# A change to a kernel

A Trainium2 kernel in Tile for eight cores. Each change is traced through the code before it is run; then its result is given, and at the end why.

## The reference

~~~python
import math
import jax, jax.numpy as jnp
from jax import lax
import numpy as np
D_MODEL = 1024
BATCH = 1
SEQ = 512
DEPTH = 1
CHUNK = 64
N_META = 16
QBLK = 128
SB_HEADS = 8
SB_HEAD_DIM = D_MODEL // SB_HEADS
DF_HEADS = 8
DF_HEAD_DIM = D_MODEL // (2 * DF_HEADS)
SB_W = SB_HEADS * SB_HEAD_DIM
DF_QK_W = DF_HEADS * 2 * DF_HEAD_DIM
DF_V_W = DF_HEADS * 2 * DF_HEAD_DIM
IN_W = 3 * SB_W + 2 * DF_QK_W + DF_V_W
D_FF = -(-(8 * D_MODEL) // (3 * 256)) * 256
EPS = 1e-6
kernel_name = 'hybrid_stickbreak_diffattn_block'
def rmsnorm(x, g):
    xf = x.astype(jnp.float32)
    y = xf * lax.rsqrt(jnp.mean(xf * xf, axis=-1, keepdims=True) + EPS)
    return (y * g.astype(jnp.float32)).astype(x.dtype)
def stick_breaking_block(q, k, v, qpos, kpos):
    z = jnp.einsum('bhqd,bhkd->bhqk', q, k).astype(jnp.float32) * (SB_HEAD_DIM ** -0.5)
    causal = kpos[None, :] < qpos[:, None]
    u = jnp.where(causal, jax.nn.log_sigmoid(-z), 0.0)
    rest = lax.cumsum(u, axis=3, reverse=True) - u
    log_a = jax.nn.log_sigmoid(z) + rest
    a = jnp.where(causal, jnp.exp(log_a), 0.0)
    return jnp.einsum('bhqk,bhkd->bhqd', a.astype(v.dtype), v)
def diff_attn_block(q, k, v, lam, slopes, qpos, kpos, qcid, kcid):
    s = jnp.einsum('bhcqd,bhckd->bhcqk', q, k).astype(jnp.float32) * (DF_HEAD_DIM ** -0.5)
    dist = jnp.abs(qpos[:, None] - kpos[None, :]).astype(jnp.float32)
    bias = -slopes[:, None, None] * dist
    mask = kcid[None, :] <= qcid[:, None]
    s = jnp.where(mask, s + bias[None, :, None], -jnp.inf)
    p = jax.nn.softmax(s, axis=-1)
    w = p[:, :, 0] - lam * p[:, :, 1]
    return jnp.einsum('bhqk,bhkd->bhqd', w.astype(v.dtype), v)
def setup_float32(seed: int = 0) -> dict:
    key = jax.random.key(0)
    ks = jax.random.split(key, 20)
    f32 = jnp.float32
    nrm = lambda k, shape, scale: (jax.random.normal(k, shape, f32) * scale)
    gain = lambda k, shape: 1.0 + 0.05 * jax.random.normal(k, shape, f32)
    return {
        'x': jax.random.normal(ks[0], (BATCH, SEQ, D_MODEL), f32),
        'meta': nrm(ks[1], (N_META, D_MODEL), 1.0),
        'norm_mix_g': gain(ks[2], (DEPTH, D_MODEL)),
        'w_in': nrm(ks[3], (DEPTH, D_MODEL, IN_W), D_MODEL ** -0.5),
        'w_gate': nrm(ks[4], (DEPTH, D_MODEL, 2 * D_MODEL), D_MODEL ** -0.5),
        'b_gate': nrm(ks[5], (DEPTH, 2 * D_MODEL), 0.1),
        'lam_q1': nrm(ks[6], (DEPTH, DF_HEAD_DIM), 0.1),
        'lam_k1': nrm(ks[7], (DEPTH, DF_HEAD_DIM), 0.1),
        'lam_q2': nrm(ks[8], (DEPTH, DF_HEAD_DIM), 0.1),
        'lam_k2': nrm(ks[9], (DEPTH, DF_HEAD_DIM), 0.1),
        'subln_g': gain(ks[10], (DEPTH, 2 * DF_HEAD_DIM)),
        'w_br_sb': nrm(ks[11], (DEPTH, SB_W, D_MODEL), SB_W ** -0.5),
        'w_br_df': nrm(ks[12], (DEPTH, DF_V_W, D_MODEL), DF_V_W ** -0.5),
        'w_out': nrm(ks[13], (DEPTH, D_MODEL, D_MODEL), D_MODEL ** -0.5),
        'norm_ffn_g': gain(ks[14], (DEPTH, D_MODEL)),
        'w_ffn_gate': nrm(ks[15], (DEPTH, D_MODEL, D_FF), D_MODEL ** -0.5),
        'w_ffn_up': nrm(ks[16], (DEPTH, D_MODEL, D_FF), D_MODEL ** -0.5),
        'w_ffn_down': nrm(ks[17], (DEPTH, D_FF, D_MODEL), D_FF ** -0.5),
        'norm_final_g': gain(ks[18], (D_MODEL,)),
    }
def reference_float32(x, meta, norm_mix_g, w_in, w_gate, b_gate, lam_q1, lam_k1, lam_q2, lam_k2,
              subln_g, w_br_sb, w_br_df, w_out, norm_ffn_g, w_ffn_gate, w_ffn_up,
              w_ffn_down, norm_final_g):
    B, S, D = x.shape
    L = N_META + S
    L_pad = -(-L // QBLK) * QBLK
    h = jnp.concatenate([
        jnp.broadcast_to(meta[None].astype(x.dtype), (B, N_META, D)),
        x,
        jnp.zeros((B, L_pad - L, D), x.dtype)], axis=1)
    pos = jnp.arange(L_pad)
    cid = jnp.where(pos < N_META, 0, (pos - N_META) // CHUNK + 1)
    slopes = jnp.exp2(-8.0 * (jnp.arange(DF_HEADS) + 1) / DF_HEADS).astype(jnp.float32)
    splits = [SB_W, 2 * SB_W, 3 * SB_W, 3 * SB_W + DF_QK_W, 3 * SB_W + 2 * DF_QK_W]
    for l in range(DEPTH):
        lam_init = 0.8 - 0.6 * math.exp(-0.3 * l)
        xn = rmsnorm(h, norm_mix_g[l])
        proj = xn @ w_in[l]
        sb_q, sb_k, sb_v, df_q, df_k, df_v = jnp.split(proj, splits, axis=-1)
        to_heads = lambda t, nh, dh: t.reshape(B, L_pad, nh, dh).transpose(0, 2, 1, 3)
        sq = to_heads(sb_q, SB_HEADS, SB_HEAD_DIM)
        sk = to_heads(sb_k, SB_HEADS, SB_HEAD_DIM)
        sv = to_heads(sb_v, SB_HEADS, SB_HEAD_DIM)
        dq = df_q.reshape(B, L_pad, DF_HEADS, 2, DF_HEAD_DIM).transpose(0, 2, 3, 1, 4)
        dk = df_k.reshape(B, L_pad, DF_HEADS, 2, DF_HEAD_DIM).transpose(0, 2, 3, 1, 4)
        dv = to_heads(df_v, DF_HEADS, 2 * DF_HEAD_DIM)
        lam = (jnp.exp(jnp.sum(lam_q1[l].astype(jnp.float32) * lam_k1[l].astype(jnp.float32)))
               - jnp.exp(jnp.sum(lam_q2[l].astype(jnp.float32) * lam_k2[l].astype(jnp.float32)))
               + lam_init)
        sb_blocks = []
        df_blocks = []
        for i in range(L_pad // QBLK):
            q0 = i * QBLK
            qe = q0 + QBLK
            lk = min(qe + CHUNK, L_pad)
            sb_blocks.append(stick_breaking_block(
                sq[:, :, q0:qe], sk[:, :, :qe], sv[:, :, :qe], pos[q0:qe], pos[:qe]))
            df_blocks.append(diff_attn_block(
                dq[:, :, :, q0:qe], dk[:, :, :, :lk], dv[:, :, :lk], lam, slopes,
                pos[q0:qe], pos[:lk], cid[q0:qe], cid[:lk]))
        o_sb = jnp.concatenate(sb_blocks, axis=2).transpose(0, 2, 1, 3).reshape(B, L_pad, SB_W)
        o_df = jnp.concatenate(df_blocks, axis=2)
        o_df = (rmsnorm(o_df, subln_g[l]) * (1.0 - lam_init)).transpose(0, 2, 1, 3).reshape(B, L_pad, DF_V_W)
        y_sb = o_sb @ w_br_sb[l]
        y_df = o_df @ w_br_df[l]
        gates = jax.nn.sigmoid(xn @ w_gate[l] + b_gate[l]).reshape(B, L_pad, 2, D)
        merged = gates[:, :, 0] * y_sb + gates[:, :, 1] * y_df
        h = h + merged @ w_out[l]
        hn = rmsnorm(h, norm_ffn_g[l])
        h = h + (jax.nn.silu(hn @ w_ffn_gate[l]) * (hn @ w_ffn_up[l])) @ w_ffn_down[l]
    y = rmsnorm(h, norm_final_g)
    return y[:, N_META:N_META + S]
_drawn_inputs = setup_float32
def setup_float32(seed=0):
    import zlib
    import numpy as np
    out = dict(_drawn_inputs(seed))
    spreads = {}
    factors = {'lam_q1': 172.336, 'lam_k2': 200.0, 'lam_k1': 8.0}
    for name, (base, spread) in spreads.items():
        noise = np.random.default_rng([zlib.crc32(name.encode()), seed]).standard_normal(out[name].shape)
        drawn = base * np.exp(spread * noise) if base else spread * noise
        out[name] = __import__('jax').numpy.asarray(drawn.astype(out[name].dtype))
    for name, factor in factors.items():
        out[name] = (out[name] * factor).astype(out[name].dtype)
    return out
def setup_inputs():
    return {k: jnp.asarray(v).astype(jnp.bfloat16) for k, v in setup_float32(0).items()}
def reference(**inputs):
    out = reference_float32(**{k: v.astype(jnp.float32) for k, v in inputs.items()})
    return jax.tree.map(lambda v: v.astype(jnp.bfloat16), out)
~~~

## The kernel

This version passes the check below. Lines that stand in the diff are not repeated here, as marked.

~~~python
# ... lines 1 to 3 stand in the diff
BF = mybir.dt.bfloat16
F32 = mybir.dt.float32
AF = mybir.ActivationFunctionType
ALU = mybir.AluOpType
AX = mybir.AxisListType
ENG = mybir.EngineType
ALL = ("core_a", "core_b", "hbm")
NEG = -1.0e30
EPS = 1e-6
LNEXP = "natural_log_exp_and_others"
def input_shard_spec():
    return {
        "w_gate": (None, None, ALL),
        "b_gate": (None, ALL),
        "w_ffn_gate": (None, None, ALL),
        "w_ffn_up": (None, None, ALL),
        "w_ffn_down": (None, ALL, None),
    }
def kernel(tc, ins, outs):
    nc = tc.nc
    V, S, G, T, Y = nc.vector, nc.scalar, nc.gpsimd, nc.tensor, nc.sync
    pid = nc.partition_id()
    x, meta = ins["x"], ins["meta"]
    HB = [(0, 128), (128, 128), (256, 96)]
# ... lines 28 to 41 stand in the diff
        r_rs = cp.tile([128, 8, 64], F32, name="r_rs")
        r_dn = [cp.tile([128, 2, 512], BF, name=f"r_dn{i}") for i in range(4)]
        r_y = cp.tile([128, 8, 512], BF, name="r_y")
        xt = [cp.tile([128, 1024], BF, name=f"xt{i}") for i in range(5)]
        vecs = cp.tile([32, 128], BF, name="vecs")
        V.memset(vecs[:], 0.0)
        wv = cp.tile([128, 8, 256], BF, name="wv", tag="u1")
        wgt = cp.tile([128, 8, 256], BF, name="wgt", tag="u2")
        w_in = {n: cp.tile([128, 8, 128], BF, name=f"w_{n}") for n in ("qs", "ks", "qd", "kd")}
        lamv = cp.tile([128, 4, 64], BF, name="lamv")
        def load_in(dst, s):
            Y.dma_start(out=dst, in_=ins["w_in"][0, :, bass.ds(pid * 128 + s * 1024, 128)].rearrange("(k p) c -> p k c", p=128))
        def load_full(name, tagged=None):
            t = cp.tile([128, 8, 1024], BF, name=f"w_{name}")
            for q in range(4):
                Y.dma_start(out=t[:, 2 * q:2 * q + 2, :],
                            in_=ins[name][0, 256 * q:256 * q + 256, :].rearrange("(k p) c -> p k c", p=128))
            return t
        with tc.manual_schedule(engines={ENG.SP}):
            Y.dma_start(out=xt[0][16:128, :], in_=x[0, 0:112, :])
            Y.dma_start(out=xt[0][0:16, :], in_=meta[:, :])
            Y.dma_start(out=vecs[0:8, :], in_=ins["norm_mix_g"][0].rearrange("(k p) -> k p", p=128))
            Y.dma_start(out=xt[1][:], in_=x[0, 112:240, :])
            Y.dma_start(out=xt[2][:], in_=x[0, 240:368, :])
            Y.dma_start(out=xt[3][:], in_=x[0, 368:496, :])
            Y.dma_start(out=xt[4][0:16, :], in_=x[0, 496:512, :])
            load_in(w_in["ks"][:], 1)
            load_in(w_in["qs"][:], 0)
            load_in(w_in["qd"][:], 3)
            load_in(w_in["kd"][:], 4)
            load_in(wv[:, :, 0:128], 2)
            load_in(wv[:, :, 128:256], 5)
            Y.dma_start(out=vecs[8:16, :], in_=ins["norm_ffn_g"][0].rearrange("(k p) -> k p", p=128))
            Y.dma_start(out=vecs[16:18, :], in_=ins["b_gate"][0].rearrange("(k p) -> k p", p=128))
            Y.dma_start(out=vecs[18:19, :], in_=ins["subln_g"][:, :])
            for i, n in enumerate(("lam_q1", "lam_k1", "lam_q2", "lam_k2")):
                Y.dma_start(out=lamv[:, i, :], in_=ins[n][0:1, :].to_broadcast([128, 64]))
            Y.dma_start(out=wgt[:], in_=ins["w_gate"][0].rearrange("(k p) c -> p k c", p=128))
            xo = cp.tile([64, 1024], BF, name="xo")
            Y.dma_start(out=xo[:], in_=x[0, bass.ds(pid * 64, 64), :])
            gfin = cp.tile([32, 512], BF, name="gfin")
            for h in range(2):
                Y.dma_start(out=gfin[16 * h:16 * h + 16, :],
                            in_=ins["norm_final_g"][512 * h:512 * h + 512].unsqueeze(0).to_broadcast([16, 512]))
# ... lines 86 to 93 stand in the diff
        G.memset(onesf[:], 1.0)
        idf = cp.tile([128, 128], F32, name="idf")
        V.tensor_copy(idf[:], idb[:])
        epst = cp.tile([128, 1], F32, name="epst")
        V.memset(epst[:], EPS)
# ... lines 99 to 105 stand in the diff
        nones = cp.tile([128, 128], BF, name="nones")
        G.memset(nones[:], -1.0)
        ntri = cp.tile([128, 128], BF, name="ntri")
        G.affine_select(out=ntri[:], in_=nones[:], pattern=[[-1, 128]], compare_op=ALU.is_gt,
                        fill=0.0, base=0, channel_multiplier=1)
        zer = cp.tile([128, 144], BF, name="zer")
        G.memset(zer[:], 0.0)
        cmask = cp.tile([128, 144], BF, name="cmask")
        G.affine_select(out=cmask[:], in_=zer[:], pattern=[[1, 144]], compare_op=ALU.is_gt,
                        fill=NEG, base=0, channel_multiplier=-1)
        vv = cp.tile([128, 5, 256], BF, name="vv")
        G.memset(vv[:, 4, :], 0.0)
        ks = cp.tile([128, 640], BF, name="ks")
        G.memset(ks[:, 528:640], 0.0)
        stab = cp.tile([128, 8], F32, name="stab")
        for h in range(8):
            G.memset(stab[:, h:h + 1], 2.0 ** -(h + 1))
        slope = cp.tile([128, 1], F32, name="slope")
        G.tensor_copy(slope[:], stab[:, bass.ds(pid, 1)])
        qa = [cp.tile([128, 512], BF, name=f"qa{c}") for c in range(2)]
        ka = [cp.tile([128, 528], BF, name=f"ka{c}") for c in range(2)]
        G.memset(ka[0][64:128, :], 0.0)
        G.memset(ka[0][64:65, 256:512], 256.0)
        G.memset(ka[0][64:65, 512:528], 512.0)
        G.iota(ka[0][96:97, 0:512], pattern=[[0, 2], [1, 256]], base=0, channel_multiplier=0, allow_small_or_imprecise_dtypes=True)
        G.iota(ka[0][96:97, 512:528], pattern=[[1, 16]], base=0, channel_multiplier=0, allow_small_or_imprecise_dtypes=True)
        G.tensor_copy(ka[1][64:97, :], ka[0][64:97, :])
        for c in range(2):
            G.tensor_copy(qa[c][64:97, :], slope[64:97, 0:1].to_broadcast([33, 512]))
        dist = cp.tile([128, 128], F32, name="dist")
        G.iota(dist[:], pattern=[[1, 128]], base=0, channel_multiplier=-1, allow_small_or_imprecise_dtypes=True)
        G.tensor_scalar(dist[:], dist[:], 0.0, -2.0, op0=ALU.max, op1=ALU.mult)
        corr = cp.tile([128, 128], BF, name="corr")
        G.tensor_scalar(corr[:], dist[:], slope[:, 0:1], None, op0=ALU.mult)
        G.memset(corr[0:64, 64:128], NEG)
        onesb = cp.tile([128, 128], BF, name="onesb")
        G.memset(onesb[:], 1.0)
        G.memset(hbz[:], 0.0)
        G.memset(zsel[:], 0.0)
        emod = cp.tile([128, 16], F32, name="emod")
        G.tensor_copy(emod[:], idf[:, 0:16])
        for r in range(1, 8):
            G.tensor_tensor(out=emod[:], in0=emod[:], in1=idf[:, 16 * r:16 * r + 16], op=ALU.add)
        pair = cp.tile([32, 2, 16], F32, name="pair")
        for h in range(2):
            G.tensor_copy(zsel[:, h, 16 * h:16 * h + 16], emod[:])
            G.tensor_scalar(pair[:, h, :], emod[0:32, :], 2.0 ** -10, None, op0=ALU.mult)
        def rsqrt(out, in_, n):
            S.activation(out, in_, AF.Ln, bias=epst[0:n, 0:1])
# ... lines 155 to 162 stand in the diff
                cc.wait_inc(cc.sems[i], inc, acquire=[out])
            S.preload_act_table_set(LNEXP)
            xg = cp.tile([128, 8, 528], BF, name="xg", tag="u3")
            rstd = cp.tile([128, 5], F32, name="rstd")
            rbc = cp.tile([128, 528], F32, name="rbc")
# ... lines 168 to 176 stand in the diff
            def nrow(i):
                return 128 if i < 4 else 16
            def x_stage(i):
                n = nrow(i)
                pt = bank((128, 8, 128), BF)
                for k in range(8):
                    T.transpose(pt[:, k, 0:n], xt[i][0:n, 128 * k:128 * k + 128], idb[0:n, 0:n])
                V.tensor_tensor(out=xg[:, :, 128 * i:128 * i + n], in0=pt[:, :, 0:n],
                                in1=vtm[:].unsqueeze(2).to_broadcast([128, 8, n]), op=ALU.mult)
                junk = wp.tile([128, 1024], BF, name="junk", tag="junk")
                S.activation(junk[0:n, :], xt[i][0:n, :], AF.Square, scale=1.0 / 32, accum_out=ssq[0:n, i:i + 1])
            def v_stage(i):
                n = nrow(i)
                pvv = bank((128, 256))
                for k in range(8):
                    T.matmul(pvv[0:n, :], lhsT=xg[:, k, 128 * i:128 * i + n], rhs=wv[:, k, :],
                             start=k == 0, stop=k == 7)
                V.tensor_scalar(vv[0:n, i, :], pvv[0:n, :], rstd[0:n, i:i + 1], None, op0=ALU.mult)
            for i in range(5):
                x_stage(i)
            rsqrt(rstd[:], ssq[:], 128)
            dg = cp.tile([128, 5, 128], F32, name="dg", tag="s_dn3")
            V.tensor_tensor(out=dg[:], in0=idf[:].unsqueeze(1).to_broadcast([128, 5, 128]),
                            in1=rstd[:].unsqueeze(2).to_broadcast([128, 5, 128]), op=ALU.mult)
            def proj(w, lo_, n):
                p = bank()
                for k in range(8):
                    T.matmul(p[:, 0:n], lhsT=w[:, k, :], rhs=xg[:, k, lo_:lo_ + n], start=k == 0, stop=k == 7)
                return p
            qs = cp.tile([128, 512], BF, name="qs")
            pks = [proj(w_in["ks"], 264 * a, 264) for a in range(2)]
            pr = bank2()
            for i in range(5):
                n = nrow(i)
                T.matmul(pr[:, i // 4, 128 * (i % 4):128 * (i % 4) + n], lhsT=onesf[0:n, :], rhs=dg[0:n, i, 0:n], start=True, stop=True,
                         skip_group_check=True)
            S.copy(rbc[:, 0:512], pr[:, 0, :])
            S.copy(rbc[:, 512:528], pr[:, 1, 0:16])
            S.preload_act_table_set("softplus")
            pqs = proj(w_in["qs"], 16, 512)
            for a in range(2):
                V.tensor_tensor(out=ks[:, 264 * a:264 * a + 264], in0=pks[a][:, 0:264], in1=rbc[:, 264 * a:264 * a + 264], op=ALU.mult)
            V.scalar_tensor_tensor(out=qs[:], in0=pqs[:], scalar=128.0 ** -0.5, in1=rbc[:, 16:528], op0=ALU.mult, op1=ALU.mult)
            p = proj(w_in["qd"], 16, 512)
            for c in range(2):
                V.scalar_tensor_tensor(out=qa[c][0:64, :], in0=p[64 * c:64 * c + 64, :], scalar=0.125,
                                       in1=rbc[64 * c:64 * c + 64, 16:528], op0=ALU.mult, op1=ALU.mult)
            q0 = [0, 112, 240, 368, 496]
            zt0 = bank()
            zt12 = bank2()
            zt = [zt0[:], zt12[:, 0, :], zt12[:, 1, :]]
            place = [(0, 0), (1, 0), (2, 0), (2, 272), (1, 400)]
            spf = [cp.tile([128, 512], F32, name=f"spf{i}", tag=f"v{i}") for i in range(3)]
            spb = [cp.tile([128, 512], BF, name=f"spb{i}") for i in range(3)]
            la = [cp.tile([128, 512], F32, name=f"la{i}", tag=f"y{i}") for i in range(3)]
            aT = [cp.tile([128, 512], BF, name=f"aT{i}") for i in range(3)]
            width = [512, 416, 416]
            def zs(tiles, j, lo_=0):
                b, o = place[j]
                return tiles[b][:, o + lo_:o + 512 - q0[j]]
            for j in (1, 2, 3, 4, 0):
                n = 512 - q0[j]
                T.matmul(zs(zt, j), lhsT=ks[:, 128 * j:128 * j + 128], rhs=qs[:, q0[j]:512], start=j <= 2, stop=False, skip_group_check=True)
                b, o = place[j]
                m0, m = (16, 112) if j == 0 else (0, min(128, n))
                T.matmul(zt[b][:, o:o + m], lhsT=idb[:], rhs=cmask[:, m0:m0 + m], start=False, stop=True, skip_group_check=True)
            for b in (1, 2, 0):
                S.activation(spf[b][:, 0:width[b]], zt[b][:, 0:width[b]], AF.Softplus)
                V.tensor_copy(spb[b][:, 0:width[b]], spf[b][:, 0:width[b]])
            S.preload_act_table_set(LNEXP)
            for a in range(2):
                p = proj(w_in["kd"], 264 * a, 264)
                for c in range(2):
                    V.tensor_tensor(out=ka[c][0:64, 264 * a:264 * a + 264], in0=p[64 * c:64 * c + 64, 0:264],
                                    in1=rbc[64 * c:64 * c + 64, 264 * a:264 * a + 264], op=ALU.mult)
            T.transpose(pv[:], vecs[:], idb[0:32, 0:32])
            V.tensor_copy(vt[:], pv[:])
            gsub = cp.tile([128, 1], F32, name="gsub")
            V.tensor_scalar(gsub[:], vt[:, 18:19], 0.8, None, op0=ALU.mult)
            lsum = cp.tile([128, 2], F32, name="lsum")
            lj = wp.tile([128, 64], F32, name="lj")
            for c in range(2):
                V.scalar_tensor_tensor(out=lj[:], in0=lamv[:, 2 * c, :], scalar=1.0, in1=lamv[:, 2 * c + 1, :],
                                       op0=ALU.mult, op1=ALU.mult, accum_out=lsum[:, c:c + 1])
            lex = cp.tile([128, 2], F32, name="lex")
            S.activation(lex[:], lsum[:], AF.Exp)
            nlam = cp.tile([128, 1], F32, name="nlam")
            V.scalar_tensor_tensor(out=nlam[:], in0=lex[:, 1:2], scalar=-0.2, in1=lex[:, 0:1], op0=ALU.add, op1=ALU.subtract)
            s_df = cp.tile([128, 512], BF, name="s_df")
            st = [{} for _ in range(4)]
            def df_scores(i):
                n = 144 + 128 * i
                n1 = min(n, 512)
                d0 = n - 128
                dn = n1 - d0
                sc = bank2()
                rem = bank((128, 2, 16)) if i == 3 else None
                for c in range(2):
                    ql = qa[c][0:97, 128 * i:128 * i + 128]
                    T.matmul(sc[:, c, 0:n1], lhsT=ql, rhs=ka[c][0:97, 0:n1], start=True, stop=False, skip_group_check=True)
                    T.matmul(sc[:, c, d0:n1], lhsT=idb[:], rhs=corr[:, 0:dn], start=False, stop=True, skip_group_check=True)
# ... lines 278 to 284 stand in the diff
                    V.tensor_tensor(out=nmx[:, 0:2], in0=nmx[:, 0:2], in1=nmx[:, 2:4], op=ALU.min)
                st[i].update(n=n, n1=n1, sc=sc, rem=rem, nmx=nmx)
# ... lines 287 to 298 stand in the diff
                V.reciprocal(rd[:], den[:, 0:2])
                V.tensor_tensor(out=rd[:, 1:2], in0=rd[:, 1:2], in1=nlam[:], op=ALU.mult)
# ... lines 301 to 308 stand in the diff
                wT = wp.tile([128, 5, 128], BF, name="wT")
                pw = bank((128, 4, 128))
                pw2 = bank((128, 128)) if nt == 5 else None
                for t in range(nt):
                    m = 128 if t < nt - 1 else 16
                    dst = pw[0:m, t, :] if t < 4 else pw2[0:m, :]
                    for c in range(2):
# ... lines 316 to 322 stand in the diff
                nt, wT = s["nt"], s["wT"]
                pod = bank((128, 128))
                for t in range(nt):
                    m = 128 if t < nt - 1 else 16
                    T.matmul(pod[:], lhsT=wT[0:m, t, :], rhs=vv[0:m, t, 128:256], start=t == 0, stop=t == nt - 1)
                oss = wp.tile([128, 2], F32, name="oss")
                oj = wp.tile([128, 128], F32, name="oj")
                S.activation(oj[:], pod[:], AF.Square, scale=128.0 ** -0.5, accum_out=oss[:, 0:1])
                rsqrt(oss[:, 1:2], oss[:, 0:1], 128)
                on = wp.tile([128, 128], BF, name="on")
                V.tensor_scalar(on[:], pod[:], oss[:, 1:2], None, op0=ALU.mult)
                s.update(on=on)
            def df_fin(i):
                pot = bank((128, 128), BF)
                T.transpose(pot[:], st[i]["on"][:], idb[:])
                V.tensor_scalar(s_df[:, 128 * i:128 * i + 128], pot[:], gsub[:, 0:1], None, op0=ALU.mult)
            v_stage(0)
            df_scores(3)
            df_exp(3)
            for j in (1, 2, 3, 4, 0):
                for j2 in range(j, 5):
                    T.matmul(zs(zt, j, q0[j2] - q0[j]), lhsT=(ntri if j2 == j else nones)[:], rhs=zs(spb, j2),
                             start=False, stop=j2 == 4, skip_group_check=True)
            for b in (1, 2, 0):
                V.tensor_tensor(out=la[b][:, 0:width[b]], in0=zt[b][:, 0:width[b]], in1=spf[b][:, 0:width[b]], op=ALU.subtract)
                S.activation(aT[b][:, 0:width[b]], la[b][:, 0:width[b]], AF.Exp)
            v_stage(1)
# ... lines 350 to 419 stand in the diff
                    T.matmul(ph[:, m, :], lhsT=wo[:, k, 128 * m:128 * m + 128], rhs=mb[:, k, :], start=False, stop=False, skip_group_check=True)
            s_hn = [cp.tile([128, 4, 64], BF, name=f"s_hn{h}") for h in range(2)]
            hsq = cp.tile([128, 8, 64], BF, name="hsq")
            pss = bank((128, 64))
            for h in range(2):
                hs = slice(4 * h, 4 * h + 4)
                for m in range(4 * h, 4 * h + 4):
                    for k in range(4, 8):
                        T.matmul(ph[:, m, :], lhsT=wo[:, k, 128 * m:128 * m + 128], rhs=mb[:, k, :], start=False, stop=k == 7, skip_group_check=True)
# ... lines 429 to 436 stand in the diff
            with tc.issue_after(cc.last_trigger.ins):
                wfd = cp.tile([128, 3, 1024], BF, name="wfd")
                G.dma_start(out=wfd[:, 0:2, :], in_=ins["w_ffn_down"][0, 0:256, :].rearrange("(k p) c -> p k c", p=128))
                G.dma_start(out=wfd[0:96, 2, :], in_=ins["w_ffn_down"][0, 256:352, :])
# ... lines 441 to 455 stand in the diff
                    for k in range(4 * half, 4 * half + 4):
# ... lines 457 to 474 stand in the diff
                                in0=acc[b][1][0:m, :].rearrange("p (r i a) -> p r i a", r=8, a=16),
                                in1=sg[0:m, :].rearrange("p (r i a) -> p r i a", r=8, a=16), op=ALU.mult)
            S.preload_act_table_set(LNEXP)
            V.memset(ssf[:], 0.0)
# ... lines 479 to 494 stand in the diff
            pf = []
            def residual(i):
                pf.append(bank())
                for h in range(2):
                    for k in range(4):
                        T.matmul(pf[i][0:32, 128 * k:128 * k + 128], lhsT=hbz[:, h, k, i, :], rhs=idb[:],
                                 start=h == 0 and k == 0, stop=False, skip_group_check=True)
            def final_sum(i):
                p = pf[i][0:32, :]
                for h in range(2):
                    T.matmul(p, lhsT=zsel[:, h, :], rhs=r_dn[i][:, h, :], start=False, stop=h == 1, skip_group_check=True)
                fj = wp.tile([32, 512], BF, name="fj", tag="gt")
# ... lines 507 to 513 stand in the diff
                V.scalar_tensor_tensor(out=s_y[pr_, :], in0=pf[i][0:32, :], scalar=rf[:, 0:1], in1=gfin[:], op0=ALU.mult, op1=ALU.mult)
                send(10 + i, r_y[pr_, :, :], s_y[pr_, :], repeat="R p f -> S p R f")
                for h in range(2):
                    Y.dma_start(out=ov[i, h], in_=r_y[32 * i + 16 * h:32 * i + 16 * h + 16, :, :])
            down(0, (0, 1))
            down(1, (0, 1))
            down(0, (2,))
            exchange(0)
            down(1, (2,))
            exchange(1)
            down(2, (0, 1, 2))
            exchange(2)
            residual(0)
# ... lines 527 to 534 stand in the diff
~~~

## The check

Each version is built for the chip and then run in the instruction-level simulator with its race detector on. The run must end, and the outputs must be finite and agree with the reference within bounds. A version can fail by a data race, a semaphore race, a deadlock, NaN or inf, wrong values, a read of memory that it has not written, or a refusal by the build. The simulator fills memory that was never written with NaN and refuses most reads of bytes that still belong to an earlier tile. Tile gives a tile its slot at its first write; tiles of one tag take their slots in the order in which the code first writes them, while other ready work may be reordered; a deadlock over slots is found when the kernel is built.

## Change 1, to the kernel above

~~~diff
--- before.py
+++ after.py
@@ -1,3 +1,4 @@
+from contextlib import ExitStack
 import concourse.bass as bass
 from concourse import mybir
 from concourse.masks import make_identity
@@ -28,14 +29,15 @@
     with (
         tc.sbuf_pool(name="const", bufs=1) as cp,
         tc.sbuf_pool(name="work", bufs=2) as wp,
-        tc.psum_pool(name="ps", bufs=4) as pp,
-        tc.psum_pool(name="ps2", bufs=2) as pp2,
     ):
+        psum = ExitStack()
+        pp = psum.enter_context(tc.psum_pool(name="ps", bufs=4))
+        pp2 = psum.enter_context(tc.psum_pool(name="ps2", bufs=2))
         def bank(shape=(128, 512), dt=F32):
             return pp.tile(list(shape), dt, name="bank", tag="bank")
         def bank2(shape=(128, 2, 512), dt=F32):
             return pp2.tile(list(shape), dt, name="bank2", tag="bank2")
-        r_gate = cp.tile([128, 8, 2, 64], BF, name="r_gate")
+        r_gate = [cp.tile([128, 8, 64], BF, name=f"r_gate{j}") for j in range(2)]
         r_sb = cp.tile([128, 8, 64], BF, name="r_sb")
         r_df = cp.tile([128, 8, 64], BF, name="r_df")
         r_hn = [cp.tile([128, 8, 4, 64], BF, name=f"r_hn{h}") for h in range(2)]
@@ -86,8 +88,6 @@
             wbs = load_full("w_br_sb")
             wbd = load_full("w_br_df")
             wo = load_full("w_out")
-            wfg = cp.tile([128, 8, 352], BF, name="wfg")
-            Y.dma_start(out=wfg[:], in_=ins["w_ffn_gate"][0].rearrange("(k p) c -> p k c", p=128))
         idb = cp.tile([128, 128], BF, name="idb")
         make_identity(nc, idb[:])
         onesf = cp.tile([128, 128], F32, name="onesf")
@@ -99,7 +99,7 @@
         zsel = cp.tile([128, 2, 32], BF, name="zsel")
         hbz = cp.tile([128, 2, 4, 4, 32], BF, name="hbz")
         ssf = cp.tile([32, 4], F32, name="ssf")
-        junkb = cp.tile([128, 512], BF, name="junkb", tag="y0")
+        junkb = cp.tile([128, 512], BF, name="junkb")
         V.memset(junkb[:], 0.0)
         ssq = cp.tile([128, 5], F32, name="ssq")
         V.memset(ssq[:], 1.0)
@@ -155,8 +155,8 @@
             S.activation(out, out, AF.Exp, scale=-0.5)
         with tc.collective(
             replica_groups=[list(range(8))],
-            shared_outs=[t[:] for t in (r_gate, r_sb, r_df, *r_hn, r_rs, *r_dn, r_y)],
-            sems=14,
+            shared_outs=[t[:] for t in (*r_gate, r_sb, r_df, *r_hn, r_rs, *r_dn, r_y)],
+            sems=15,
         ) as cc, tc.manual_schedule(engines={ENG.PE, ENG.Activation}):
             def send(i, out, in_, **kw):
                 inc = cc.remote_dma_broadcast_einops(out, in_, remote_sem=cc.sems[i], **kw)
@@ -168,9 +168,11 @@
             vt = cp.tile([128, 32], F32, name="vt")
             gmix, gffn, bg = vt[:, 0:8], vt[:, 8:16], vt[:, 16:18]
             vtm = cp.tile([128, 8], F32, name="vtm")
-            pwarm = bank2()
-            for _ in range(6):
-                T.matmul(pwarm[:, 0, :], lhsT=junkb[:, 0:128], rhs=junkb[:], start=True, stop=True)
+            def warm(n):
+                pw_ = bank2()
+                for _ in range(n):
+                    T.matmul(pw_[:, 0, :], lhsT=junkb[:, 0:128], rhs=junkb[:], start=True, stop=True)
+            warm(5)
             pv = bank((128, 32), BF)
             T.transpose(pv[:, 0:8], vecs[0:8, :], idb[0:8, 0:8])
             V.tensor_copy(vtm[:], pv[:, 0:8])
@@ -278,7 +280,7 @@
                     if i == 3:
                         T.matmul(rem[:, c, :], lhsT=ql, rhs=ka[c][0:97, 512:528], start=True, stop=False, skip_group_check=True)
                         T.matmul(rem[:, c, :], lhsT=idb[:], rhs=corr[:, dn:128], start=False, stop=True, skip_group_check=True)
-                nmx = wp.tile([128, 4], F32, name="nmx")
+                nmx = wp.tile([128, 4], F32, name="nmx", bufs=4)
                 V.tensor_reduce(out=nmx[:, 0:2], in_=sc[:, :, 0:n1], axis=AX.X, op=ALU.max, negate=True)
                 if i == 3:
                     V.tensor_reduce(out=nmx[:, 2:4], in_=rem[:], axis=AX.X, op=ALU.max, negate=True)
@@ -287,12 +289,15 @@
             def df_exp(i):
                 s = st[i]
                 n1, nmx, rem, sc = s["n1"], s["nmx"], s["rem"], s["sc"]
-                pe = wp.tile([128, 2, 528], BF, name="pe", tag="pe")
-                den = wp.tile([128, 4], F32, name="den")
+                pe = wp.tile([128, 2, 528], BF, name="pe", tag="pe", bufs=4)
+                den = wp.tile([128, 4], F32, name="den", bufs=4)
                 for c in range(2):
                     S.activation(pe[:, c, 0:n1], sc[:, c, 0:n1], AF.Exp, bias=nmx[:, c:c + 1], accum_out=den[:, c:c + 1])
                     if i == 3:
                         S.activation(pe[:, c, 512:528], rem[:, c, :], AF.Exp, bias=nmx[:, c:c + 1], accum_out=den[:, 2 + c:3 + c])
+                s.update(pe=pe, den=den)
+            def df_norm(i):
+                den = st[i]["den"]
                 if i == 3:
                     V.tensor_tensor(out=den[:, 0:2], in0=den[:, 0:2], in1=den[:, 2:4], op=ALU.add)
                 rd = wp.tile([128, 2], F32, name="rd")
@@ -301,8 +306,9 @@
                 dgs = wp.tile([128, 2, 128], BF, name="dgs")
                 for c in range(2):
                     V.tensor_scalar(dgs[:, c, :], idb[:], rd[:, c:c + 1], None, op0=ALU.mult)
-                s.update(pe=pe, dgs=dgs)
+                st[i].update(dgs=dgs)
             def df_trans(i):
+                df_norm(i)
                 s = st[i]
                 pe, dgs = s["pe"], s["dgs"]
                 nt = i + 2
@@ -316,7 +322,7 @@
                         T.matmul(dst, lhsT=pe[:, c, 128 * t:128 * t + m], rhs=dgs[:, c, :], start=c == 0, stop=c == 1)
                 nf = nt - 1
                 V.tensor_copy(wT[:, 0:nf, :], pw[:, 0:nf, :])
-                S.copy(wT[0:16, nf, :], pw[0:16, nf, :] if nf < 4 else pw2[0:16, :])
+                V.tensor_copy(wT[0:16, nf, :], pw[0:16, nf, :] if nf < 4 else pw2[0:16, :])
                 s.update(wT=wT, nt=nt)
             def df_out(i):
                 s = st[i]
@@ -350,70 +356,79 @@
             df_scores(2)
             df_exp(2)
             v_stage(2)
-            df_trans(3)
             v_stage(3)
             v_stage(4)
+            df_scores(1)
+            df_exp(1)
+            df_trans(3)
             po = bank()
             for j in range(5):
                 T.matmul(po[:, q0[j]:512], lhsT=vv[:, j, 0:128], rhs=zs(aT, j), start=j == 0, stop=j == 4, skip_group_check=True)
             s_sb = cp.tile([128, 512], BF, name="s_sb")
             V.tensor_copy(s_sb[:], po[:])
             send(0, r_sb[:], s_sb[:].rearrange("p (s t) -> p s t", s=8), rearrange="R p S t -> S p R t")
-            s_gate = cp.tile([128, 8, 2, 64], BF, name="s_gate")
-            def gate_proj(j):
-                p = proj(wgt[:, :, 128 * j:128 * j + 128], 16, 512)
+            s_gate = [cp.tile([128, 8, 64], BF, name=f"s_gate{j}") for j in range(2)]
+            pgt = {}
+            def gate_proj(j, half):
+                if half == 0:
+                    pgt[j] = bank()
+                for k in range(4 * half, 4 * half + 4):
+                    T.matmul(pgt[j][:], lhsT=wgt[:, k, 128 * j:128 * j + 128], rhs=xg[:, k, 16:528], start=k == 0, stop=k == 7, skip_group_check=True)
+            def gate_fin(j):
                 gt = wp.tile([128, 512], F32, name="gt", tag="gt")
-                V.tensor_tensor(out=gt[:], in0=p[:], in1=rbc[:, 16:528], op=ALU.mult)
+                V.tensor_tensor(out=gt[:], in0=pgt[j][:], in1=rbc[:, 16:528], op=ALU.mult)
                 V.tensor_scalar(gt[:], gt[:], bg[:, j:j + 1], -80.0, op0=ALU.add, op1=ALU.max)
-                return gt
-            def gate_fin(j, gt):
                 S.activation(gt[:], gt[:], AF.Exp, scale=-1.0)
                 S.activation(gt[:], gt[:], AF.Ln, bias=onesf[:, 0:1])
-                S.activation(s_gate[:, :, j, :], gt[:].rearrange("p (s t) -> p s t", s=8), AF.Exp, scale=-1.0)
-            df_scores(1)
-            df_exp(1)
+                S.activation(s_gate[j][:], gt[:].rearrange("p (s t) -> p s t", s=8), AF.Exp, scale=-1.0)
+            def gate_send(j):
+                send((2, 14)[j], r_gate[j][:], s_gate[j][:], rearrange="R p S t -> S p R t")
+            df_scores(0)
+            df_exp(0)
             df_out(3)
             df_trans(2)
-            g0 = gate_proj(0)
-            df_scores(0)
-            df_exp(0)
-            gate_fin(0, g0)
+            gate_proj(0, 0)
+            gate_proj(0, 1)
+            df_fin(3)
+            df_out(2)
             df_trans(1)
-            df_out(2)
-            df_fin(3)
-            g1 = gate_proj(1)
+            gate_fin(0)
+            gate_send(0)
+            df_trans(0)
             df_out(1)
-            df_trans(0)
             df_fin(2)
+            gate_proj(1, 0)
             df_out(0)
-            gate_fin(1, g1)
-            send(2, r_gate[:], s_gate[:], rearrange="R p S j t -> S p R j t")
+            gate_proj(1, 1)
             df_fin(1)
-            gate = r_gate[:].rearrange("p r j t -> p (r j) t")
-            pys = bank((128, 8, 64))
+            gate_fin(1)
             def branch(py, w, r, ms):
                 for m in ms:
                     for k in range(8):
                         T.matmul(py[:, m % py.shape[1], :], lhsT=w[:, k, 128 * m:128 * m + 128], rhs=r[:, k, :], start=k == 0, stop=k == 7)
+            pys = bank((128, 8, 64))
             branch(pys, wbs, r_sb, range(4))
             df_fin(0)
             send(1, r_df[:], s_df[:].rearrange("p (s t) -> p s t", s=8), rearrange="R p S t -> S p R t")
+            gate_send(1)
             with tc.issue_after(cc.last_trigger.ins):
+                wfg = cp.tile([128, 8, 352], BF, name="wfg")
+                G.dma_start(out=wfg[:], in_=ins["w_ffn_gate"][0].rearrange("(k p) c -> p k c", p=128))
                 wfu = cp.tile([128, 8, 352], BF, name="wfu")
                 G.dma_start(out=wfu[:], in_=ins["w_ffn_up"][0].rearrange("(k p) c -> p k c", p=128))
             branch(pys, wbs, r_sb, range(4, 8))
-            mg0 = cp.tile([128, 8, 64], F32, name="mg0", tag="v0")
-            V.tensor_tensor(out=mg0[:], in0=gate[:, 0:8, :], in1=pys[:], op=ALU.mult)
             ph = bank((128, 8, 64))
             for m in range(8):
                 T.matmul(ph[:, m, :], lhsT=xo[:, 128 * m:128 * m + 128], rhs=idb[0:64, 0:64], start=m == 0, stop=False, skip_group_check=True)
+            mg0 = cp.tile([128, 8, 64], F32, name="mg0", tag="v0")
+            V.tensor_tensor(out=mg0[:], in0=r_gate[0][:], in1=pys[:], op=ALU.mult)
             mb = cp.tile([128, 8, 64], BF, name="mb")
             for h in range(2):
                 hs = slice(4 * h, 4 * h + 4)
                 pyd = bank((128, 4, 64))
                 branch(pyd, wbd, r_df, range(4 * h, 4 * h + 4))
                 mg1 = wp.tile([128, 4, 64], F32, name="mg1")
-                V.tensor_tensor(out=mg1[:], in0=gate[:, 8 + 4 * h:12 + 4 * h, :], in1=pyd[:], op=ALU.mult)
+                V.tensor_tensor(out=mg1[:], in0=r_gate[1][:, hs, :], in1=pyd[:], op=ALU.mult)
                 V.tensor_tensor(out=mb[:, hs, :], in0=mg0[:, hs, :], in1=mg1[:], op=ALU.add)
             for k in range(4):
                 for m in range(8):
@@ -429,8 +444,10 @@
                 V.tensor_tensor(out=s_hn[h][:], in0=ph[:, hs, :], in1=gffn[:, hs].unsqueeze(2).to_broadcast([128, 4, 64]), op=ALU.mult)
                 send(3 + h, r_hn[h][:], s_hn[h][:], repeat="R p k t -> S p R k t")
                 S.activation(hsq[:, hs, :], ph[:, hs, :], AF.Square, scale=1.0 / 32)
+            warm(4)
             for k in range(8):
                 T.matmul(pss[:], lhsT=onesb[:], rhs=hsq[:, k, :], start=k == 0, stop=k == 7)
+            warm(4)
             hr = cp.tile([128, 64], F32, name="hr")
             rsqrt(hr[:], pss[:], 128)
             send(5, r_rs[:], hr[:], repeat="R p t -> S p R t")
@@ -441,15 +458,13 @@
             for h in range(2):
                 V.tensor_copy(hbz[:, h, :, :, 16 * h:16 * h + 16], ph[:, 4 * h:4 * h + 4, :].rearrange("p k (i a) -> p k i a", a=16))
             S.preload_act_table(AF.Silu)
+            psum.close()
+            pp = psum.enter_context(tc.psum_pool(name="ps3", bufs=8))
             hid = cp.tile([128, 3, 512], BF, name="hid", tag="u3")
             rs = r_rs[:].rearrange("p r t -> p (r t)")
             acc = []
             for b in range(3):
-                if b < 2:
-                    t = bank2()
-                    acc.append((t[:, 0, :], t[:, 1, :]))
-                else:
-                    acc.append((bank()[:], bank()[:]))
+                acc.append((bank()[:], bank()[:]))
             def ffn(b, half):
                 o, m = HB[b]
                 for w, t in zip((wfg, wfu), acc[b]):
@@ -457,18 +472,16 @@
                         T.matmul(t[0:m, :], lhsT=w[:, k, o:o + m], rhs=r_hn[half][:, :, k % 4, :], start=k == 0, stop=k == 7, skip_group_check=True)
             for b in range(3):
                 ffn(b, 0)
-            rp = cp.tile([1, 4, 8, 16], F32, name="rp")
-            V.tensor_copy(rp[:], r_rs[0:1, :, :].rearrange("p r (i a) -> p i r a", a=16))
-            prc = bank((128, 4))
+            rcol = cp.tile([128, 4], F32, name="rcol")
+            rj = wp.tile([128, 8, 16], F32, name="rj", tag="gt")
             for i in range(4):
-                T.matmul(prc[:, i:i + 1], lhsT=rp[0:1, i, :, :].rearrange("p r a -> p (r a)"), rhs=onesf[0:1, 0:1],
-                         start=True, stop=True, skip_group_check=True)
-            rcol = cp.tile([128, 4], F32, name="rcol")
-            V.tensor_copy(rcol[:], prc[:])
+                V.scalar_tensor_tensor(out=rj[:], in0=r_rs[:, :, 16 * i:16 * i + 16], scalar=1.0,
+                                       in1=idf[:].rearrange("p (r a) -> p r a", a=16), op0=ALU.mult, op1=ALU.mult,
+                                       accum_out=rcol[:, i:i + 1])
             for b, (o, m) in enumerate(HB):
                 ffn(b, 1)
                 tg = wp.tile([128, 512], F32, name="tg", tag="gt")
-                sg = wp.tile([128, 512], F32, name="sg", tag="pe")
+                sg = wp.tile([128, 512], F32, name="sg", tag="pe", bufs=4)
                 V.tensor_tensor(out=tg[0:m, :], in0=acc[b][0][0:m, :], in1=rs[0:m, :], op=ALU.mult)
                 S.activation(sg[0:m, :], tg[0:m, :], AF.Silu)
                 V.tensor_tensor(out=hid[0:m, b, :].rearrange("p (i r a) -> p r i a", r=8, a=16),
@@ -479,16 +492,16 @@
             pds = {}
             def down(i, bs):
                 if i not in pds:
-                    pds[i] = bank2()
+                    pds[i] = (bank(), bank())
                 for h in range(2):
                     for b in bs:
                         o, m = HB[b]
-                        T.matmul(pds[i][:, h, :], lhsT=hid[0:m, b, 128 * i:128 * i + 128], rhs=wfd[0:m, b, 512 * h:512 * h + 512],
+                        T.matmul(pds[i][h][:], lhsT=hid[0:m, b, 128 * i:128 * i + 128], rhs=wfd[0:m, b, 512 * h:512 * h + 512],
                                  start=b == 0, stop=b == 2, skip_group_check=True)
             def exchange(i):
                 s_dn = cp.tile([128, 2, 512], BF, name=f"s_dn{i}", tag=("u1", "u2", "v1", "v2")[i])
-                V.tensor_scalar(s_dn[:, 0, :], pds[i][:, 0, :], rcol[:, i:i + 1], None, op0=ALU.mult)
-                S.activation(s_dn[:, 1, :], pds[i][:, 1, :], AF.Copy, scale=rcol[:, i:i + 1])
+                V.tensor_scalar(s_dn[:, 0, :], pds[i][0][:], rcol[:, i:i + 1], None, op0=ALU.mult)
+                S.activation(s_dn[:, 1, :], pds[i][1][:], AF.Copy, scale=rcol[:, i:i + 1])
                 send(6 + i, r_dn[i][:], s_dn[:], rearrange="R (S a) h f -> S (R a) h f")
             s_y = cp.tile([128, 512], BF, name="s_y")
             ov = outs[0][0].rearrange("(r i a) (h f) -> i h a r f", i=4, a=16, h=2)
@@ -507,7 +520,7 @@
                 S.activation(fj[:], p, AF.Square, accum_out=ssf[:, i:i + 1])
             def final_out(i):
                 pr_ = slice(32 * i, 32 * i + 32)
-                pq = bank2((32, 1))
+                pq = bank((32, 1))
                 T.matmul(pq[:], lhsT=pair[:].rearrange("p h a -> p (h a)"), rhs=ssf[:, i:i + 1], start=True, stop=True)
                 rf = wp.tile([32, 1], F32, name="rf")
                 rsqrt(rf[:], pq[:], 32)
@@ -527,8 +540,14 @@
             final_sum(0)
             down(3, (0, 1, 2))
             exchange(3)
+            residual(1)
+            final_sum(1)
             final_out(0)
-            for i in range(1, 4):
-                residual(i)
-                final_sum(i)
-                final_out(i)
+            residual(2)
+            final_sum(2)
+            final_out(1)
+            residual(3)
+            final_out(2)
+            final_sum(3)
+            final_out(3)
+            psum.close()
~~~

### Trace

1. Hunks in order.
 - PSUM pools `ps` (4 x 1 bank) and `ps2` (2 x 2 banks) move into an ExitStack `psum`.
 - `r_gate`/`s_gate` split from `[128,8,2,64]` into two `[128,8,64]` tiles, one per j; `sems` goes from 14 to 15, and the new gate sends use indices 2 and 14.
 - The `wfg` load moves from SP to the GpSimd queue after the last trigger; `junkb` loses tag `y0`.
 - `warm(n)` takes a `bank2` tile per call (5, later 4 and 4 matmuls).
 - `nmx`, `den`, `pe` get 4 bufs; `df_norm` is split off; one copy moves from ScalarE to VectorE.
 - The order of scores, trans, out and gate stages changes; `gate_proj` is halved, with PSUM kept in `pgt`.
 - `mg0` and `mg1` read `r_gate[0][:]` and `r_gate[1][:, hs, :]`.
 - `psum.close()`, then `ps3` with 8 one-bank slots; `acc`, `pds`, `pq` use `bank()`.
 - `rcol` comes from a diagonal pick instead of matmuls; the tail order of residual/sum/out changes.

2. Space. The const pool sums to 184064 bytes per partition: receive tiles 30720, `xt` 10240, the three full weights 49152, `wfg`+`wfu` 11264, `xg` 8448, `wfd` 6144, `junkb` now 1024 of its own, and the rest as declared, with `y0` still there for `la0`. The work pool: 2-buf tags 16064 (`junk` 4096, `gt` 4096, `wT` 2560, `mg1` 2048, others), 4-buf tags 8704 (`pe` 4 x 2112). The total is 208832. The Trainium skill gives 224 KiB less 16 KiB of descriptor scratch, about 212992 bytes, so 4160 remain.

3. Does the `bank2` tag deadlock with PE and ScalarE in written order? First writes: warm, `pr`, `zt12`, sc3, sc2, sc1, sc0, warm, warm. sc2 needs `zt12` or sc3 free: the last readers of `zt12` are the `la` subtractions and they precede `df_scores(2)`. sc1 needs one of the two slots free too: `df_exp(3)`, which reads sc3, is earlier on ScalarE. So does sc0: `df_exp(2)`, which reads sc2, is earlier. The two late warms follow `df_exp(0)`. Each release depends only on earlier work.

4. Does the `bank` tag deadlock? From the reordering: pvv2, pvv3, pvv4, rem is already read by `df_exp(3)`, then pw and pw2 of trans(3), `po`, pod3, pw of trans(2), `pgt[0]`, pot3, pod2, pw of trans(1). `pgt[0]` is held until `V.tensor_tensor(out=gt[:], in0=pgt[j][:]...)`, which needs only its matmuls, `rbc` and a `gt` slot. pod3 needs Square and the rsqrt pair, which stand in `df_out(3)` itself on ScalarE. `pgt[1]` spans pod0 only before its second half. Later `ph`, `pys`, two `pyd` and `pss`: `pys` frees through `mg0`, which needs the gate 0 data sent long before. At each first write, some slot's release points to no later PE or ScalarE instruction.

5. `pe`, `den` and `dgs`: `df_exp(3,2,1,0)` now run before trans(2), so up to four `pe` live; 4 bufs cover all i. `dgs` and `rd` are written and read within `df_trans`. `st[i]["den"]` and `["pe"]` are set by `s.update(pe=pe, den=den)` before `df_norm`.

6. PSUM pool swap. `pp` is a local of `kernel`, so `bank` sees the rebinding. `ph`'s last read is the `hbz` copy, before `psum.close()`; `pss` is read by `rsqrt(hr...)`. Both pools close in reverse order of entry, and no old tile is named afterwards. In `ps3`, `acc` takes 6 slots and `pds[0]` 2, making 8. `pds[1]` needs two slots freed, such as `acc[0]`'s, whose readers follow `ffn(0,1)`, before any `down`. `pds[2]` can take `acc[1]`'s slots, `pf[0]` one of `acc[2]`'s, and the later `pf` and `pq` can take those freed by earlier exchanges.

7. Semaphores: 0, 2, 1, 14, 3, 4, 5, 6–9, 10–13: fifteen distinct indices for 15 semaphores. Each is used by one send.

8. `rcol`: partition p picks (r,a) with 16r+a=p from `r_rs[:, :, 16i:16i+16]`. `pss` uses an all-ones stationary operand, so every partition holds each token's value, and `hid` is laid out `(i r a)`. The pick gives token 64r+16i+a for row p. It matches. In `final_out`, `pf` is appended in order 0..3, so `pf[i]` exists; `final_sum(i)` precedes `final_out(i)` every time.

9. `wfg` is loaded before `ffn` by a tracked DMA, after the trigger of `gate_send(1)`. `junkb` is kept for the late warms by its own slot, and `la0` no longer shares that slot.

10. Gate indexing. Which feature block does each entry of `r_gate[j]` hold? The shard is `"w_gate": (None, None, ALL)`, so a core holds 256 of 2048 columns, and `wgt[:, k, 128*j:128*j+128]` takes local half j. The earlier version read `r_gate[:].rearrange("p r j t -> p (r j) t")`, then `gate[:, 0:8]` for the first branch and `gate[:, 8 + 4h:...]` for the second. So core r's half j is global block 2r+j, contiguous shards; blocks 0..7 are gate 0 (cores 0..3, both halves) and 8..15 gate 1 (cores 4..7).

11. Does the new read keep that map? `gate_send(j)` sends half j of every core, by the same pattern `R p S t -> S p R t` as `r_sb`, so `r_gate[0][:, r, :]` is global block 2r. `mg0` multiplies `pys[:, m, :]`, feature block m, by `r_gate[0][:, m, :]`:
 - m=0: block 0, right.
 - m=1: block 2, should be 1.
 - m=4: block 8, which belongs to gate 1.
 - m=7: block 14, should be 7.
 For the second branch, `r_gate[1][:, m, :]` is block 2m+1 where 8+m is needed: m=0 gives 1 instead of 8; m=4 gives 9 instead of 12; m=7 gives 15, right.
 Could a changed load restore it? The shard spec, the `wgt` DMA, the `b_gate` DMA and `bg[:, j:j+1]` are not in the diff. Nothing permutes `wbs`, `wbd` or `wo` either. The mismatch stands: 14 of 16 blocks use another feature's gate.

12. Size: gates are sigmoids of roughly unit-variance values, so a wrong gate differs by some tenths. The merged result goes through `wo` into the residual and the whole FFN. All values stay finite.

13. Weighing: the space margin and the PSUM slot order close, and so do the semaphores. The gate block permutation occurs on every schedule and no line undoes it. The forecast is a run that ends with finite but wrong outputs.

Verdict before the run: it gives wrong values (chance of passing: 4 in 100).

### Result

The version gave wrong values.

~~~text
AssertionError: relative error 2.740909e-01 > 2e-2
assert 0.2740909000661635 < 0.02
~~~

## Trying a fix

Steps 10 and 11 found the fault behind the relative error 2.740909e-01, above the bound 2e-2: the `mg0` and `mg1` lines take the local half `j` for the branch. Both readers must interleave the two receive tiles; the split sends can stay.

~~~diff
--- before.py
+++ after.py
@@ -422,5 +422,7 @@
                 T.matmul(ph[:, m, :], lhsT=xo[:, 128 * m:128 * m + 128], rhs=idb[0:64, 0:64], start=m == 0, stop=False, skip_group_check=True)
             mg0 = cp.tile([128, 8, 64], F32, name="mg0", tag="v0")
-            V.tensor_tensor(out=mg0[:], in0=r_gate[0][:], in1=pys[:], op=ALU.mult)
+            for j in range(2):
+                V.tensor_tensor(out=mg0[:].rearrange("p (r j) t -> p r j t", j=2)[:, :, j, :], in0=r_gate[j][:, 0:4, :],
+                                in1=pys[:].rearrange("p (r j) t -> p r j t", j=2)[:, :, j, :], op=ALU.mult)
             mb = cp.tile([128, 8, 64], BF, name="mb")
             for h in range(2):
@@ -429,5 +431,7 @@
                 branch(pyd, wbd, r_df, range(4 * h, 4 * h + 4))
                 mg1 = wp.tile([128, 4, 64], F32, name="mg1")
-                V.tensor_tensor(out=mg1[:], in0=r_gate[1][:, hs, :], in1=pyd[:], op=ALU.mult)
+                for j in range(2):
+                    V.tensor_tensor(out=mg1[:].rearrange("p (r j) t -> p r j t", j=2)[:, :, j, :], in0=r_gate[j][:, 4 + 2 * h:6 + 2 * h, :],
+                                    in1=pyd[:].rearrange("p (r j) t -> p r j t", j=2)[:, :, j, :], op=ALU.mult)
                 V.tensor_tensor(out=mb[:, hs, :], in0=mg0[:, hs, :], in1=mg1[:], op=ALU.add)
             for k in range(4):
~~~

Block m now reads core m//2, half m%2, and block 8+m reads core 4+m//2, so all 16 blocks match. No space or semaphore is added. `mg0` now also waits for index 14, whose send depends on nothing after it, so `pys` still frees without a cycle. What remains is a second numeric slip hidden by this one, perhaps in `rcol` or the tail, but their index arithmetic checks out. Chance of passing: 93 in 100.

The patched version passed the check.

The pass confirms that the interleaved reads match the gate blocks and that the wait of `mg0` on index 14 closes no cycle; it was not run on a chip. The patch cures the fault and keeps both sends. It gives up what the change had by mistake, all of `mg0` multiplied before the second send's data arrives: only the even blocks of `mg0` can now do that. It adds three VectorE instructions. The printed code shows no other reader of `r_gate` to mend.

## Why change 1 failed

The deciding rule comes from the shard spec and the reference: columns are split contiguously over the cores, so local half j of core r is block 2r+j, while the reshape to `(2, D)` puts the branch number outermost. Before the change, the layout `[128, 8, 2, 64]` and the view `(r j)` kept that order. A chip would compute the same wrong indices, as the code alone settles; this was not run on one.

The trace in hindsight. The forecast before the run was right. Step 10 decided it, and step 11 carried it through; its count of 14 wrong blocks recounts correctly. Step 2 recounts to 208832 bytes with 4160 left. Step 5 is false in "up to four `pe` live": the matmuls of `df_trans(3)` that read its `pe` stand on TensorE before `df_scores(0)`, whose scores `df_exp(0)` needs, so at most three are live at once. Its conclusion that 4 bufs suffice still holds. Step 12's "unit-variance values" is an estimate. The patched version passed with the same space, slots and semaphores, so those doubts are settled for the simulator. The trace named no second fault, and the run showed none.

To carry over. When a gathered tensor is split by a local index that was interleaved with the core index, recompute which global block each (core, local half) pair holds and compare it with the block each reader needs, for the first, a middle and the last block.
